# Transformer block: modulated FFN, two-branch attention mixer, Strassen-style split-precision FFN products

A Trainium2 kernel in Tile, and a series of changes to it. Each change is traced through the code, then its result is given.

The kernel runs feed-forward layers and an attention mixer over 1024 rows of width 1024, with fp32 matmul operands split into high and low F32R parts, which the feed-forward layers multiply in three matmuls. In `ffn`, each `Matrix` forms a Strassen-style product from seven block products, accumulating in PSUM banks of tags `pa` and `pb` and moving results to the 13 `q` slots. `half1_blocks` is a generator that prepares the operand blocks T1 to T4 and B22 a step at a time between matrix products. In the mixer, `av` transposes attention weights in pairs of blocks and accumulates high and low passes into one bank `pav` per call. Data dependencies and slot releases order the engines, and `tc.issue_after` adds chosen same-engine orderings.

## The inputs

The reference program's inputs, by name, type and shape:

~~~text
x: float32 [1, 1024, 1024]
c: float32 [1, 1024]
w_ada: float32 [1, 1024, 9216]
b_ada: float32 [1, 9216]
norm_pre: float32 [1, 3, 1024]
norm_post: float32 [1, 3, 1024]
ffn1_w_gate: float32 [1, 1024, 2816]
ffn1_w_up: float32 [1, 1024, 2816]
ffn1_w_down: float32 [1, 2816, 1024]
w_in: float32 [1, 1024, 5120]
da_lambda_q1: float32 [1, 64]
da_lambda_k1: float32 [1, 64]
da_lambda_q2: float32 [1, 64]
da_lambda_k2: float32 [1, 64]
da_subln: float32 [1, 128]
w_branch_sb: float32 [1, 512, 1024]
w_branch_da: float32 [1, 512, 1024]
w_out: float32 [1, 1024, 1024]
ffn2_w_gate: float32 [1, 1024, 2816]
ffn2_w_up: float32 [1, 1024, 2816]
ffn2_w_down: float32 [1, 2816, 1024]
~~~

## The kernel

This version passes the check below. Parts that the changes do not touch are left out, as marked.

~~~python
import math
from contextlib import ExitStack
import numpy as np
import concourse.bacc as bacc
import concourse.bass as bass
import concourse.tile as tile
from concourse import mybir
from concourse.bass_utils import run_bass_kernel_spmd
from concourse.masks import make_identity
F32 = mybir.dt.float32
F32R = mybir.dt.float32r
BF16 = mybir.dt.bfloat16
AF = mybir.ActivationFunctionType
ALU = mybir.AluOpType
PSUM = bass.MemoryType.PSUM
DRAM = bass.MemoryType.DRAM
P = 128
D = 1024
S = 1024
NK = D // P
NT = S // P
HALF = 512
DFF = 2816
NFF = DFF // P
EPS = 1e-6
NEG = -1e30
DA_HEADS = 4
HD = 64
LAMBDA_INIT = 0.8 - 0.6 * math.exp(-0.3 * 0)
NPAIR = NFF // 2
ROWS = 4
QT = 13
NFIRST = 3
STEPS = ((6, 8, 10), (0, 3, 6, 9), (1, 3, 5, 7), (2, 6, 9), (2, 5, 8), (4, 6, 8))
STG = 6
SB = 6
WIDE = 4
EXP_LN_TABLE = 6
SCALE = 1.0 / math.sqrt(HD)
def build(ctx, tc, A, out):
    nc = tc.nc
    V, ACT, PE, POOL, SP = nc.vector, nc.scalar, nc.tensor, nc.gpsimd, nc.sync
    const = ctx.enter_context(tc.tile_pool(name="const", bufs=1))
    dram = ctx.enter_context(tc.tile_pool(name="dram", bufs=1, space=DRAM))
    upool = ctx.enter_context(tc.tile_pool(name="upool", bufs=1))
    wpool = ctx.enter_context(tc.tile_pool(name="wpool", bufs=1))
    extra = {}
    mpool = ctx.enter_context(tc.tile_pool(name="mpool", bufs=1))
    ident = const.tile([P, P], F32, name="ident")
    make_identity(nc, ident)
    ones = const.tile([P, P], F32, name="ones")
    V.memset(ones, 1.0)
    colsT = const.tile([P, 128], F32, name="colsT")
    badaT, npreT, npostT = colsT[:, :72], colsT[:, 72:96], colsT[:, 96:120]
    few = const.tile([P, 24], F32, name="few")
# ... lines 56 to 58 left out
    const.tile([P, 24], F32, name="spare")
    h_dram = [dram.tile([NT, P, D], F32, name=f"h_dram{i}") for i in range(2)]
    def bank_bufs(tag):
        return {"bufs": 6} if tag == "pa" else {}
    c_dram = dram.tile([1, D], F32, name="c_dram")
    def mod_sum(w, c, col, add, scale=1.0):
        return V.tensor_tensor_reduce(out=w, in0=w, in1=c, scale=scale, scalar=add, op0=ALU.mult, op1=ALU.add, accum_out=col)
    def mod_col(mp, j, c, add, scale=None, t=None):
        if t is None:
            t = const.tile([P, NK], F32, name=f"modcol{j}")
        for k in range(NK):
            w = mp.tile([P, D], F32, name="wada", tag="row", bufs=ROWS - 1)
# ... lines 71 to 74 left out
    def pre_cols(i):
        return badaT[:, (3 * i + 1) * NK:(3 * i + 2) * NK], npreT[:, i * NK:(i + 1) * NK]
    def post_cols(i):
        return badaT[:, (3 * i + 2) * NK:(3 * i + 3) * NK], npostT[:, i * NK:(i + 1) * NK]
    def prepare_pre(i):
        add, scale = pre_cols(i)
        return V.scalar_tensor_tensor(add, add, 1.0, scale, ALU.add, ALU.mult)
# ... lines 82 to 88 left out
    def silu_c(mp):
        c = mp.tile([P, D], F32, name="csil", tag="csil")
        SP.dma_start(c, c_dram.broadcast_to([P, D]))
        return c
    def mods(mp, i, c):
        b = yield from mod_col(mp, 3 * i, c, badaT[:, 3 * i * NK:(3 * i + 1) * NK])
        a = yield from mod_col(mp, 3 * i + 1, c, *pre_cols(i))
        ab[i] = a, b
    def mod_gate(mp, i, c):
        wide = mp.tile([P, 32], F32, name=f"gcol{i}", tag="gcol", bufs=1)
        V.memset(wide, 0.0)
        yield from mod_col(mp, 3 * i + 2, c, *post_cols(i), t=wide[:, :NK])
        turned = mp.tile([P, 32], F32, name=f"grow{i}", tag="growT", bufs=1)
        V.transpose(turned, wide)
        row = dram.tile([1, D], F32, name=f"g_dram{i}")
# ... lines 104 to 110 left out
    def split(src, pool=None, tag="ws", bufs=4, eng=V):
        raw = wpool.tile([P, D], F32, name="raw", tag="raw", bufs=2)
        SP.dma_start(raw, src)
        h = (pool or wpool).tile([P, D], F32R, name="wsH", tag=tag + "H", bufs=bufs)
        l = (pool or wpool).tile([P, D], F32R, name="wsL", tag=tag + "L", bufs=bufs)
        made[:] = ACT.copy(h, raw).ins, eng.tensor_sub(l, raw, h.bitcast(F32)).ins
        return h, l
    def rstd_of(src, parts=1):
        junk = mpool.tile([P, D + 64], BF16, name="junk", tag="junk", bufs=1)
        ss = mpool.tile([P, 2], F32, name="ss", tag="ss", bufs=4)
# ... lines 121 to 125 left out
        sq = mpool.tile([P, 1], F32, name="sq", tag="sq", bufs=4)
        ACT.activation(sq, ss[:, 0:1], AF.Sqrt, bias=eps)
        r = mpool.tile([P, 1], F32, name="rs", tag="rs", bufs=4)
        V.reciprocal(r, sq)
        return r
    def u_tile(c, k, half):
        pool = upool if half == 0 else extra["u1"]
        return pool.tile([P, HALF], F32R, name=f"u{c}{k}_{half}", tag=f"u{c}{k}_{half}")
    U, kept = {}, {}
    def pre_norm(src, eng=V):
        r = rstd_of(src)
        if eng is ACT:
            ACT.mul(src, src, r)
        else:
            eng.tensor_scalar_mul(src, src, r)
    def modulate(mp, ps, k, half, ab, mtag="u32", bufs=3, eng=V):
        a, b = ab
        u32 = mp.tile([P, HALF], F32, name="u32", tag=mtag, bufs=bufs)
        ACT.activation(u32, ps, AF.Identity, bias=b[:, k:k + 1], scale=a[:, k:k + 1])
        H, L = u_tile("H", k, half), u_tile("L", k, half)
# ... lines 146 to 148 left out
    def transposed(psum, hn, k, half, tag):
        ps = psum.tile([P, HALF], F32, name="tps", tag=tag, **bank_bufs(tag))
        for q in range(4):
            PE.transpose(ps[:, q * P:(q + 1) * P], hn[4 * half + q][:, k * P:(k + 1) * P], ident)
        return ps
    def transpose_half(mp, psum, hn, half, ab, ks=range(NK), tag="gu", **kw):
        for k in ks:
            modulate(mp, transposed(psum, hn, k, half, tag), k, half, ab, **kw)
            yield
    def mm3(ps, pairs):
        n = len(pairs)
        for i, ((aH, aL), (bH, bL)) in enumerate(pairs):
            PE.matmul(ps, aH, bH, start=i == 0, stop=False)
            PE.matmul(ps, aH, bL, start=False, stop=False)
            PE.matmul(ps, aL, bH, start=False, stop=i == n - 1)
    def wproj(ps, w, half):
        H, L = w
        mm3(ps, [((H[:, k * P:(k + 1) * P], L[:, k * P:(k + 1) * P]), U[k, half]) for k in range(NK)])
    def rstds(pool, srcs):
        n = len(srcs)
        ss = pool.tile([P, 4], F32, name="ss4", tag="ss4", bufs=2)
        for j, src in enumerate(srcs):
            junk = mpool.tile([P, D + 64], BF16, name="junk", tag="junk", bufs=1)
            ACT.activation(junk[:, :D], src, AF.Square, scale=1.0 / 32.0, accum_out=ss[:, j:j + 1])
            yield
        sq = pool.tile([P, 4], F32, name="sq4", tag="sq4", bufs=2)
        ACT.activation(sq[:, :n], ss[:, :n], AF.Sqrt, bias=eps)
        r = pool.tile([P, 4], F32, name="rs4", tag="rs4", bufs=2)
        V.reciprocal(r[:, :n], sq[:, :n])
        return r
    def post_norm_tile(y, g, res, dst, parts=1, tail=False):
        r = rstd_of(y, parts)
        cuts = [slice(0, HALF), slice(HALF, D)] if tail else [slice(0, D)]
# ... lines 182 to 186 left out
    def halves(pool, src, tag, bufs, w=HALF, eng=V):
        h = pool.tile([P, w], F32R, name=tag + "H", tag=tag + "H", bufs=bufs)
        l = pool.tile([P, w], F32R, name=tag + "L", tag=tag + "L", bufs=bufs)
# ... lines 190 to 194 left out
    def take_first(hn, q):
        return V.tensor_sub(hn[q][:, :HALF], hn[4 + q][:, :HALF], hn[q][:, :HALF])
    def half1_blocks(pools, fp, psum, hn, abi, tag, taken=None):
        a, b = abi
        def operands(pool, names):
            for n in names:
                TB[n] = [[pool.tile([P, HALF], F32R, name=f"{n}{hl}", tag=f"{n}{hl}", bufs=4) for _ in range(4)] for hl in "HL"]
        operands(pools[0], ("T2", "B22", "T1"))
        if taken is not hn:
            for q in range(4):
                take_first(hn, q)
        def tile(n):
            return fp.tile([P, HALF], F32, name=n, tag="q", bufs=QT)
        def put(n, j, t):
            h, l = TB[n]
            h, l = h[j], l[j]
            ACT.copy(h, t)
            V.tensor_sub(l, t, h.bitcast(F32))
        def block(n, k, half, scale, bias, tag):
            t = tile(n)
            ACT.activation(t, transposed(psum, hn, k, half, tag), AF.Identity, bias=bias, scale=scale)
            return t
        b22, t2, early = [], [], set()
        for j in range(4):
            t1 = block("t1", j, 0, a[:, j:j + 1], 0.0, "pa")
            b22.append(block("b22", j + 4, 1, a[:, j + 4:j + 5], b[:, j + 4:j + 5], tag))
            t2.append(tile("t2"))
            V.tensor_sub(t2[j], b22[j], t1)
            put("T2", j, t2[j])
            put("T1", j, t1)
            if j in kept:
                V.tensor_sub(t2[j], kept.pop(j), t2[j])
                early.add(j)
            yield
        yield
        operands(pools[1], ("T3", "T4"))
        for j in range(4):
            put("B22", j, b22[j])
        for j in range(4):
            if j not in early:
                H21, L21 = (t.bitcast(F32) for t in U[j + 4, 0])
                V.tensor_sub(t2[j], H21, t2[j])
                V.tensor_add(t2[j], t2[j], L21)
            put("T4", j, t2[j])
        yield
        for j in range(4):
            t3 = block("t3", j, 1, a[:, j:j + 1], b[:, j:j + 1], tag)
            V.tensor_sub(t3, b22[j], t3)
            put("T3", j, t3)
        yield
    TB = {}
    def first_half(n, j):
        return U[j, 0] if n == "B11" else U[j + 4, 0]
    def product(ps, w, bs, first, blocks=range(4)):
        H, L = w
        for k in blocks:
            ks = slice(k * P, (k + 1) * P)
            bH, bL = bs(k)
            PE.matmul(ps, H[:, ks], bH, start=first and k == 0, stop=False, skip_group_check=not first)
            PE.matmul(ps, H[:, ks], bL, start=False, stop=False, skip_group_check=not first)
            PE.matmul(ps, L[:, ks], bH, start=False, stop=k == 3, skip_group_check=not first)
    class Matrix:
        def __init__(self, fp, psum, src, gate):
            self.fp, self.psum, self.src, self.gate = fp, psum, src, gate
            self.c, self.w, self.parts = {}, None, None
        def load(self, raw=None, **kw):
            wH, wL = self.raw_halves(self.src[:, 0:2], raw, **kw)
            self.w = {"A11": (wH[:, :HALF], wL[:, :HALF]), "A12": (wH[:, HALF:], wL[:, HALF:])}
        def raw_halves(self, src, raw, **kw):
            if raw is None:
                raw = wpool.tile([P, 2, HALF], F32, name="raw", tag="raw", bufs=2)
                SP.dma_start(raw, src)
            self.r1 = raw
            return halves(wpool, raw.rearrange("p a b -> p (a b)"), "ws", 4, D, **kw)
        def sums(self, late, again, tag="s"):
            r1 = self.r1
            if again:
                pool, t = (wpool, "raw") if tag == "s" else (late, "r0")
                r1 = pool.tile([P, 2, HALF], F32, name="raw", tag=t, bufs=2)
                SP.dma_start(r1, self.src[:, 0:2])
            r2 = self.r2 = self.fp.tile([P, 2, HALF], F32, name="raw2", tag="raw2", bufs=2)
            SP.dma_start(r2, self.src[:, 2:4])
            s21 = late.tile([P, 2, HALF], F32, name="s21", tag=tag, bufs=4)
            self.s34 = s34 = late.tile([P, 2, HALF], F32, name="s34", tag=tag, bufs=4)
            V.tensor_add(s21[:, 1], r2[:, 0], r2[:, 1])
            V.tensor_sub(s21[:, 0], s21[:, 1], r1[:, 0])
            H = wpool.tile([P, D], F32R, name="wsH", tag="wsH", bufs=4)
            L = wpool.tile([P, D], F32R, name="wsL", tag="wsL", bufs=4)
# ... lines 283 to 291 left out
        def sums34(self):
            H, L = halves(wpool, self.s34.rearrange("p a b -> p (a b)"), "ws", 4, D)
            self.w["S3"], self.w["S4"] = (H[:, :HALF], L[:, :HALF]), (H[:, HALF:], L[:, HALF:])
        def last(self):
            self.w["A22"] = halves(wpool, self.r2[:, 1], "ws", 4, D)
        def q(self):
            return self.fp.tile([P, HALF], F32, name="q", tag="q", bufs=QT)
        def out(self, n, src):
            if self.gate is None:
                t = src if n != "C21" else self.q()
                ACT.activation(t, src, AF.Silu)
            else:
                t = self.gate.c[n]
                self.product = V.tensor_mul(t, src, t)
            self.c[n] = t
        def start_parts(self):
            self.bank = self.psum.tile([P, HALF], F32, name="bank", tag="pa", bufs=6)
            for k in range(4):
                product(self.bank, self.w["A11"], lambda k: first_half("B11", k), True, (k,))
                if k == 3 and not self.held:
                    self.copy11()
                yield
            tag, bufs = self.second
            b = self.psum.tile([P, HALF], F32, name="bank2", tag=tag, bufs=bufs)
            for k in range(4):
                product(b, self.w["A12"], lambda k: first_half("B21", k), True, (k,))
                if k < 3:
                    yield
            if self.c11 is None:
                self.copy11()
            V.tensor_add(self.c11, b, self.c11)
            self.out("C11", self.c11)
        def copy11(self):
            self.c11 = self.q()
            return ACT.copy(self.c11, self.bank)
        second, held, c11 = ("pb", 1), False, None
        def part(self, n=1):
            if self.parts is None:
                if self.w is None:
                    self.load()
                self.parts = self.start_parts()
            for _ in range(n):
                next(self.parts, None)
        def start(self):
            self.part(8)
        def p6(self):
            product(self.bank, self.w["S2"], block_of("T2"), False)
            self.c12 = self.q()
            ACT.copy(self.c12, self.bank)
        def p5(self):
            self.b = self.psum.tile([P, HALF], F32, name="bank2", tag="pb", bufs=1)
            product(self.b, self.w["S1"], block_of("T1"), True)
            self.c22 = self.q()
            self.copied = ACT.copy(self.c22, self.b)
        def p7(self):
            product(self.bank, self.w["S3"], block_of("T3"), False)
            self.added = V.tensor_add(self.c22, self.bank, self.c22)
            self.out("C22", self.c22)
        def p3(self):
            product(self.b, self.w["S4"], block_of("B22"), False)
            V.tensor_add(self.c12, self.b, self.c12)
            self.out("C12", self.c12)
        def p4(self):
            product(self.bank, self.w["A22"], block_of("T4"), False)
            self.out("C21", self.bank)
    def block_of(n):
        H, L = TB[n]
        return lambda k: (H[k], L[k])
# ... lines 360 to 399 left out
    def hidden(late, c, hs, hd):
        a11, a12, a21, a22 = hs["C11"], hs["C21"], hs["C12"], hs["C22"]
        s21 = late.tile([P, 2, HALF], F32, name="s21", tag="s", bufs=4)
        s34 = late.tile([P, 2, HALF], F32, name="s34", tag="s", bufs=4)
# ... lines 404 to 407 left out
        for n, t in (("A11", a11), ("A12", a12), ("A22", a22)):
            hd[n, c] = dram.tile([P, HALF], F32, name=f"hd_{n}_{c}_{len(hd)}")
# ... lines 410 to 412 left out
    def store_queue(c):
        return POOL if c == NPAIR - 1 else SP
    def both(hd, n0, n1, c, t):
        d = dram.tile([P, 2, HALF], F32, name=f"d_{n0}_{c}")
        hd[n0, c], hd[n1, c] = d[:, 0], d[:, 1]
        store_queue(c).dma_start(d, t)
    def down_sums(fp, late, src, c, hd):
        r1 = wpool.tile([P, 2, HALF], F32, name="raw", tag="raw", bufs=2)
        SP.dma_start(r1, src[:, 0:2])
        r2 = fp.tile([P, 2, HALF], F32, name="raw2", tag="raw2", bufs=2)
        SP.dma_start(r2, src[:, 2:4])
        t21 = late.tile([P, 2, HALF], F32, name="t21", tag="s", bufs=4)
        t34 = late.tile([P, 2, HALF], F32, name="t34", tag="s", bufs=4)
# ... lines 426 to 429 left out
        both(hd, "T2", "T1", c, t21)
        both(hd, "T3", "T4", c, t34)
    def ffn(wg, wu, wd, start, pending, steps_fn, per_pair, steps2_fn, i, res_src, dst):
        hd = {}
        with tc.tile_pool(name="ffa", bufs=1, side="left", reuse_waits="tile") as fp, \
                tc.tile_pool(name="ffa_ps", bufs=1, space=PSUM, reuse_waits="tile") as psum:
            mats = {}
            def pair(c):
                g = Matrix(fp, psum, A[wg][c], None)
                mats[c] = g, Matrix(fp, psum, A[wu][c], g)
                return mats[c]
            first = [m for c in range(NFIRST) for m in pair(c)]
            start(fp, psum, first)
            with tc.tile_pool(name="fft", bufs=1, side="left", reuse_waits="tile") as tp, ExitStack() as more:
                pools = [tp]
                later = pending(pools, fp, psum, tag="y")
                for n, m in enumerate(first):
                    m.start()
                    if n:
                        next(later)
                with tc.tile_pool(name="ffs", bufs=1, side="left", reuse_waits="tile") as sp:
                    for m in first[:2]:
                        m.sums(sp, True, "s0")
                    for m in first[:2]:
                        m.sums34()
                pools.append(more.enter_context(tc.tile_pool(name="fft2", bufs=1, side="left", reuse_waits="tile")))
                next(later)
                for m in first[:2]:
                    m.p6()
                first[0].p5()
                for _ in later:
                    pass
                yp.close()
                with tc.tile_pool(name="late", bufs=1, side="right", reuse_waits="tile") as late:
                    steps = steps_fn(late)
                    def follow(n):
                        if n % 2 and n // 2 < NFIRST - 1:
                            hidden(late, n // 2, mats[n // 2][1].c, hd)
                        if n > 1:
                            if n % 2 == 0:
                                down_sums(fp, late, A[wd][n // 2 - 1], n // 2 - 1, hd)
                            for _ in range((per_pair(n // 2) + n % 2) // 2):
                                next(steps, None)
                    rest_first(late, first, follow)
                    for c in range(NFIRST, NPAIR):
                        for second, m in enumerate(pair(c)):
                            if second:
                                down_sums(fp, late, A[wd][c], c, hd)
                            m.start()
                            def between(m=m, c=c):
                                with tc.issue_after(m.summed.ins):
                                    hidden(late, c - 1, mats[c - 1][1].c, hd)
                                    if c == NFIRST + 1:
                                        down_sums(fp, late, A[wd][NFIRST - 1], NFIRST - 1, hd)
# ... lines 484 to 491 left out
        with tc.tile_pool(name="ffb0", bufs=1, side="left", reuse_waits="tile") as np_, \
                tc.tile_pool(name="ffb", bufs=1, side="left", reuse_waits="tile") as fp, \
                tc.tile_pool(name="nrm", bufs=1, side="left", reuse_waits="tile") as nrm, \
                tc.tile_pool(name="ffb_ps", bufs=4, space=PSUM, reuse_waits="tile") as psum:
            grow = np_.tile([P, D], F32, name="grow", tag="grow")
# ... lines 497 to 501 left out
            B = {"B11": 0, "B21": 2, "B22": 3}
            loads = []
            after[:] = [loads]
            def raw(n, c, cols=slice(0, HALF)):
                t = fp.tile([P, HALF], F32, name="stg", tag="stg", bufs=STG)[:, cols]
                loads.append(SP.dma_start(t, (A[wd][c][:, B[n]] if n in B else hd[n, c])[:, cols]))
                return t
            def mm(ps, s, t, ts, first, last, check, part=(0, 1, 2)):
                (sH, sL), (tH, tL) = s, t
                for n, (a, b) in enumerate(((sH, tH), (sH, tL), (sL, tH))):
                    if n in part:
                        PE.matmul(ps, a[:, ts], b, start=first and n == 0, stop=last and n == 2, skip_group_check=not check)
# ... lines 514 to 517 left out
            def finish(t):
                res = np_.tile([P, D], F32, name="res", tag="res", bufs=res_bufs)
# ... lines 520 to 524 left out
            def finish_all(ts):
                res, late = {}, []
                def load_res(t):
                    res[t] = np_.tile([P, D], F32, name="res", tag="res", bufs=res_bufs)
                    SP.dma_start(res[t], res_src(t))
                def moved():
                    with tc.issue_after(loads[-1].ins):
                        while late:
                            late.pop(0)()
# ... lines 534 to 555 left out
            for p, (sn, tn, bk) in enumerate((("A11", "B11", "A"), ("A12", "B21", "B"), ("S2", "T2", "A"), ("S1", "T1", "B"),
                                              ("S4", "B22", "B"), ("S3", "T3", "A"), ("A22", "T4", "A"))):
                if p in (0, 1, 3):
                    banks[bk] = [psum.tile([P, HALF], F32, name="bank" + bk, tag="p" + bk) for _ in range(4)]
# ... lines 560 to 576 left out
                        def block(c, s, t, ms=range(4), **kw):
                            for m in ms:
                                mm(bank[m], s, t, slice(m * P, (m + 1) * P), fresh and c == 0, c == NPAIR - 1, fresh, **kw)
# ... lines 580 to 599 left out
                    def ordered(c, f):
                        with ExitStack() as ahead:
                            for ins in () if c == 0 else copies[:2] if c < 3 else copies:
                                ahead.enter_context(tc.issue_after(ins))
                            return f()
                    def left(c):
                        cols = slice(0, HALF) if c < WIDE else slice(0, 256)
                        s = halves(fp, raw(sn, c, cols), "sb", SB, cols.stop)
                        return s, halves(fp, raw(tn, c), "tb", NPAIR)
                    def right(c):
                        return halves(fp, raw(sn, c, slice(256, HALF)), "sb", SB, 256)
                    def unit(c, ms, s, off):
                        ordered(max(c, 1), lambda: next(due, None))
                        for m in ms:
                            mm(bank[m], s, ts[c], slice(m * P - off, (m + 1) * P - off), False, c == NPAIR - 1, False)
# ... lines 615 to 671 left out
    def open_y():
        ypool[:] = [yp.enter_context(tc.tile_pool(name="ypool", bufs=1, side="right", reuse_waits="tile"))]
    def y_tile(t):
        return ypool[0].tile([P, D], F32, name=f"y{t}", tag=f"y{t}")
    open_y()
    xt = []
    def load_x(t):
        xt.append(y_tile(t))
        SP.dma_start(xt[t], A["x"][t * P:(t + 1) * P, :])
    def start0(fp, psum, mats):
        with tc.tile_pool(name="ff0", bufs=1, side="left", reuse_waits="tile") as sp:
            start0_(sp, fp, psum, mats)
    def start0_(sp, fp, psum, mats):
        ccol = sp.tile([P, NK], F32, name="ccol", tag="ccol")
# ... lines 686 to 693 left out
        def queue(engine, f, *args, **kw):
            with tc.issue_after(queued[engine]) if engine in queued else ExitStack():
                i = f(*args, **kw)
            queued[engine] = i.ins
            return i
        def on_v(f, *args, **kw):
            return queue("V", f, *args, **kw)
        def on_a(f, *args, **kw):
            return queue("A", f, *args, **kw)
        c = sp.tile([P, D], F32, name="csil", tag="csil")
        spread = []
        for h in range(2):
            ps = psum.tile([P, HALF], F32, name="cps", tag="pa", bufs=6)
# ... lines 707 to 709 left out
        acol = const.tile([P, NK], F32, name="acol0")
        bcol = const.tile([P, NK], F32, name="bcol0")
        ab[0] = acol, bcol
        rows, raws = {}, {}
        def load_row(j):
            rows[j] = sp.tile([P, D], F32, name="w0", tag="row", bufs=10)
            SP.dma_start(rows[j], A["wada"][j])
        def load_raw(i):
            raws[i] = sp.tile([P, 2, HALF], F32, name="raw0", tag="raw0", bufs=4)
            SP.dma_start(raws[i], mats[i].src[:, 0:2])
# ... lines 720 to 726 left out
        def shift(k):
            return on_v(mod_sum, rows[k], c, bcol[:, k:k + 1], badaT[:, k:k + 1])
        def scale(k):
            add, mul = pre_cols(0)
            return on_v(mod_sum, rows[NK + k], c, acol[:, k:k + 1], add[:, k:k + 1], mul[:, k:k + 1])
        ss = sp.tile([P, NT], F32, name="ss8", tag="ss8")
        sq = sp.tile([P, NT], F32, name="sq8", tag="sq8")
        rs = sp.tile([P, NT], F32, name="rs8", tag="rs8")
        def square(t):
            junk = mpool.tile([P, D + 64], BF16, name="junk", tag="junk", bufs=1)
            on_a(ACT.activation, junk[:, :D], xt[t], AF.Square, scale=1.0 / 32.0, accum_out=ss[:, t:t + 1])
        def root(t0, t1):
            on_a(ACT.activation, sq[:, t0:t1], ss[:, t0:t1], AF.Sqrt, bias=eps)
        def inverse(t0, t1):
            on_v(V.reciprocal, rs[:, t0:t1], sq[:, t0:t1])
        def normed(t, engine):
            if engine is ACT:
                on_a(ACT.mul, xt[t], xt[t], rs[:, t:t + 1])
            else:
                on_v(V.tensor_scalar_mul, xt[t], xt[t], rs[:, t:t + 1])
        def weights(m, raw):
            H, L = (wpool.tile([P, D], F32R, name="ws" + n, tag="ws" + n, bufs=4) for n in "HL")
            m.r1 = raw
            m.w = {n: (H[:, i * HALF:(i + 1) * HALF], L[:, i * HALF:(i + 1) * HALF]) for i, n in enumerate(("A11", "A12"))}
            flat = raw.rearrange("p a b -> p (a b)")
            on_a(ACT.copy, H, flat)
            return lambda: on_v(V.tensor_sub, L, flat, H.bitcast(F32))
        for m in mats[1:3]:
            m.second = "pa", 6
        for m in mats[:4]:
            m.held = True
        for t in range(4):
            square(t)
# ... lines 760 to 767 left out
            else:
                normed(t, ACT)
        low = weights(mats[0], raws[0])
        shift(0)
        scale(0)
        ps = transposed(psum, xt, 0, 0, "y")
        for k in range(NK):
            pool, tag, bufs = (sp, "u32", 3) if k < 4 else (fp, "q", QT)
            u32 = pool.tile([P, HALF], F32, name="u32", tag=tag, bufs=bufs)
            on_a(ACT.activation, u32, ps, AF.Identity, bias=bcol[:, k:k + 1], scale=acol[:, k:k + 1])
            if k + 1 < NK:
                ps = transposed(psum, xt, k + 1, 0, "y")
            H, L = u_tile("H", k, 0), u_tile("L", k, 0)
# ... lines 781 to 814 left out
            if k == 3:
                load_raw(3)
            for i, m in enumerate(mats[:3]):
                if k < 4 and i <= k:
                    m.part(k + 1 if i == k else 1)
                elif k >= 4:
                    m.part()
        inverse(7, 8)
        normed(7, V)
        low = weights(mats[3], raws[3])
        for q in (1, 2, 3, 0):
            on_v(take_first, xt, q)
        low()
        mats[3].part(4)
        started.append(queued["V"])
        SP.dma_start(c_dram, c[0:1, :])
    def start_half(fp, psum, mats):
        pass
    def pending0(pools, fp, psum, tag):
        return half1_blocks(pools, fp, psum, xt, ab[0], tag, xt)
    def steps1(mp):
        with tc.issue_after(started[0]):
            prepare_cols()
        c = silu_c(mp)
        yield from mod_gate(mp, 0, c)
        yield from mods(mp, 1, c)
        yield from mod_gate(mp, 1, c)
    def steps1b(mp):
        yield from mods(mp, 2, silu_c(mp))
    def steps2(mp):
        yield from mod_gate(mp, 2, silu_c(mp))
    def no_steps(mp):
        yield
# ... lines 848 to 852 left out
def mixer(e):
# ... lines 854 to 858 left out
    V, ACT, PE, POOL, SP = nc.vector, nc.scalar, nc.tensor, nc.gpsimd, nc.sync
    split, mm3, wproj, ident = n.split, n.mm3, n.wproj, n.ident
    g_d = dram.tile([2, NK, P, S], F32, name="g_d")
    y_d = dram.tile([2, 2, 2, P, 2, HALF], F32, name="y_d")
    stack0, stack = ExitStack(), ExitStack()
    n.extra["u1"] = stack0.enter_context(tc.tile_pool(name="u1", bufs=1, side="left", reuse_waits="tile"))
    with tc.tile_pool(name="mixa", bufs=1, side="left", reuse_waits="tile") as pa, \
            tc.tile_pool(name="mix_ps", bufs=2, space=PSUM, reuse_waits="tile") as psum, stack:
        lo, hi = slice(0, HD), slice(HD, P)
        class Job:
            def __init__(self, srcs):
                self.srcs = srcs
                self.order = (0, 1)
                self.w = None
                self.it = None
            def load(self):
                if self.w is None:
                    self.w = [split(s) for s in self.srcs]
            def step(self):
                if self.it is None:
                    self.load()
                    self.it = self.run()
                return next(self.it, self) is not self
# ... lines 882 to 891 left out
            def columns(self, half):
                ps = psum.tile([P, HALF], F32, name="pps", tag="gu")
                H, L = self.w[0]
                yield from self.product(ps, [((H[:, k * P:(k + 1) * P], L[:, k * P:(k + 1) * P]), U[k, half]) for k in range(NK)])
                return ps
            def run(self):
                for half in self.order:
                    yield from self.half(half)
                    yield
        class QJob(Job):
            def __init__(self, block, scale):
                super().__init__([A["win"][block]])
                self.scale = scale
            def half(self, half):
                if half == 0:
                    self.out = pa.tile([P, 2, S], F32R, name="q", tag="q", bufs=2)
# ... lines 908 to 913 left out
        class KJob(Job):
            def __init__(self, block):
                super().__init__([A["win"][block]])
            def half(self, half):
                if half == 0:
                    self.out = (pa.tile([P, 2, S], F32R, name="kd", tag="kd", bufs=2),
                                pa.tile([P, 2, S], F32R, name="kl", tag="kl", bufs=2))
# ... lines 921 to 928 left out
        class GateJob(Job):
            def __init__(self, gi, c):
                super().__init__([A["win"][24 + gi * 8 + c]])
                self.dst = g_d[gi, c]
            def half(self, half):
                ps = yield from self.columns(half)
                gt = pa.tile([P, HALF], F32, name="gt", tag="gt", bufs=2)
                ACT.copy(gt, ps)
                SP.dma_start(self.dst[:, half * HALF:(half + 1) * HALF], gt)
        class VJob(Job):
            def __init__(self, branch, c):
                super().__init__([A["wv"][branch, c, kh] for kh in range(2)])
                self.sb = branch == 0
            def half(self, half):
                if half == 0:
                    self.out = pa.tile([P, NT, 4, 2, HD] if self.sb else [P, NT, 2, 256], F32R, name="v", tag="v")
                v = self.out
                for t in range(4 * half, 4 * half + 4):
                    ts = slice((t % 4) * P, (t % 4 + 1) * P)
                    ps = psum.tile([P, HALF], F32, name="vps", tag="z", bufs=3)[:, :256]
# ... lines 949 to 956 left out
                    H, L = (v[:, t, :, 0], v[:, t, :, 1]) if self.sb else (v[:, t, 0], v[:, t, 1])
# ... lines 958 to 967 left out
        def advance(n):
            if n > 0 and keep[0]:
                with tc.issue_after(last_pe[0].ins):
                    advance_(n)
            else:
                advance_(n)
# ... lines 974 to 982 left out
        def qk(q, k, i, qb, c0, c1):
            z = psum.tile([P, HALF], F32, name="z", tag="z", bufs=3)[:, :c1 - c0]
            qs = slice(qb * P, (qb + 1) * P)
            kd, kl = k
            PE.matmul(z, q[:, i, qs], kd[:, i, c0:c1], start=True, stop=False)
            last_pe[0] = PE.matmul(z, q[:, i, qs], kl[:, i, c0:c1], start=False, stop=True)
            return z
        def pieces(qb):
            L = (qb + 1) * P
            return L, [(c0, min(c0 + HALF, L)) for c0 in range(0, L, HALF)]
        hook = [None]
        def av(w0, w1, j, fill):
            def transpose(g):
                ps = psum.tile([P, 2, 256], F32, name="trp", tag="tr", bufs=2)
                for i in range(2):
                    kb = 2 * g + i
                    ks = slice(kb * P, (kb + 1) * P)
                    if kb <= 2 * j:
                        PE.transpose(ps[:, i, :P], w0[:, ks], ident)
                    last_pe[0] = PE.transpose(ps[:, i, P:] if kb <= 2 * j else ps[:, i, :P], w1[:, ks], ident)
                tH = mp.tile([P, 2, 256], F32R, name="tH", tag="tH", bufs=3)
                tL = mp.tile([P, 2, 256], F32R, name="tL", tag="tL", bufs=3)
                ps, h, l = (t.rearrange("p a b -> p (a b)")[:, :HALF if g < j else 3 * P] for t in (ps, tH, tL))
                ACT.copy(h, ps)
                last_low[0] = V.tensor_sub(l, ps, h.bitcast(F32)).ins
                return tH, tL
            def group(low, g, t):
                for i in range(2):
                    kb = 2 * g + i
                    half = kb == 2 * j + 1
                    qs = slice(P, 256) if half else slice(0, 256)
                    mms(low, kb, t[:, i, :P] if half else t[:, i], qs, kb == 2 * j and not low, kb == 1 and low == 1)
            def hooked():
                if hook[0] is not None:
                    hook[0]()
                    hook[0] = None
            nxt = transpose(j)
            mms = yield
            if j == 0:
                hooked()
            for g in range(j, -1, -1):
                tH, tL = nxt
                if g > 0:
                    nxt = transpose(g - 1)
                    if g == 1:
                        hooked()
                fill(2)
                group(0, g, tH)
                if g < j:
                    group(1, g + 1, low)
                low = tL
            group(1, 0, low)
        def run_av(it, mms):
            try:
                it.send(mms)
            except StopIteration:
                pass
        def y_dst(branch, k, rows, j):
            return y_d[branch, j // 2, k // 2, rows, k % 2, (j % 2) * 256:(j % 2 + 1) * 256]
        def sb_weights(hp, par, j, q, k, fill):
            ws = []
            for qb in (2 * j, 2 * j + 1):
                L, cuts = pieces(qb)
                be = mp.tile([P, S], F32, name="be", tag="wa", bufs=4)
                f = mp.tile([P, S], F32, name="f", tag="wb", bufs=2)
                for c0, c1 in cuts:
                    z = qk(q, k, par, qb, c0, c1)
                    if c1 == L:
                        PE.matmul(z[:, c1 - P - c0:], identb, mask_sb, start=False, stop=True, skip_group_check=True)
                    ACT.activation(be[:, c0:c1], z, AF.Sigmoid)
                    last_act[0] = ACT.activation(f[:, c0:c1], z, AF.Sigmoid, scale=-1.0)
                    fill(1)
                yield
                for c0, c1 in cuts[::-1]:
                    fr = f[:, c0:c1][:, ::-1]
                    with tc.issue_after(last_low[0]) if last_low[0] is not None else ExitStack():
                        V.tensor_tensor_scan(fr, fr, fr, 1.0 if c1 == L else f[:, c1:c1 + 1], ALU.mult, ALU.bypass)
                    e = min(c1, L - 1)
                    V.tensor_mul(be[:, c0:e], be[:, c0:e], f[:, c0 + 1:e + 1])
                ws.append(be)
            yield ws
        def sb_out(hp, par, j, it, vt, fill):
            h = 2 * hp + par
            pav = psum.tile([P, HALF], F32, name="pav", tag="av", bufs=1)
            def mms(low, kb, w, qs, first, last):
                PE.matmul(pav[:, qs], vt[:, kb, h % 4].rearrange("p a d -> p (a d)"), w, start=first, stop=last)
            run_av(it, mms)
            y = mp.tile([P, 256], F32, name="ysb", tag="y32", bufs=2)
            ACT.copy(y[:HD], pav[hi, :256])
            V.tensor_add(y[:HD], pav[lo, :256], y[:HD])
            SP.dma_start(y_dst(0, hp, (lo, hi)[par], j), y[:HD])
        def da_weights(h, j, q, k, fill):
            slope = 2.0 ** (-8.0 * (h + 1) / DA_HEADS)
            ws = []
            for qb in (2 * j, 2 * j + 1):
                L, cuts = pieces(qb)
                es, rs = [], []
                for m in range(2):
                    ex = mp.tile([P, S], F32, name="ex", tag="wa" if m == 0 else "wb", bufs=4 if m == 0 else 2)
                    mx = mp.tile([P, 2], F32, name="mx", tag="mx", bufs=4)
# ... lines 1083 to 1087 left out
                    nm = mp.tile([P, 1], F32, name="nm", tag="nm", bufs=4)
# ... lines 1089 to 1091 left out
                    sm = mp.tile([P, 1], F32, name="sm", tag="sm", bufs=4)
                    ACT.activation(ex[:, :L], ex[:, :L], AF.Exp, bias=nm, scale=slope, accum_out=sm)
                    r = mp.tile([P, 1], F32, name="r", tag="r", bufs=4)
# ... lines 1095 to 1097 left out
                r2 = mp.tile([P, 1], F32, name="r2", tag="r2", bufs=4)
# ... lines 1099 to 1103 left out
        def da_out(h, j, it, vt, fill):
            pav = psum.tile([P, HALF], F32, name="pav", tag="av", bufs=1)
            o = pav[:, :256]
            def mms(low, kb, w, qs, first, last):
                cs = slice((h % 2) * P, (h % 2 + 1) * P)
                last_pe[0] = PE.matmul(o[:, qs], vt[:, kb, 0, cs], w, start=first, stop=last)
                if not low:
                    PE.matmul(o[:, qs], vt[:, kb, 1, cs], w, start=False, stop=False)
            run_av(it, mms)
            ms = mp.tile([P, 280], F32, name="ms", tag="ms", bufs=1)[:, :256]
            y = mp.tile([P, 256], F32, name="yda", tag="y32", bufs=2)
# ... lines 1115 to 1117 left out
            pn = psum.tile([P, HALF], F32, name="pn", tag="z", bufs=3)[:, :256]
            PE.matmul(pn, n.ones, ms, start=True, stop=True)
            V.tensor_scalar(ms, pn, 1.0 / P, EPS, ALU.mult, ALU.add)
            ln = mp.tile([P, 256], F32, name="ln", tag="ln", bufs=1)
# ... lines 1122 to 1129 left out
        def qk_jobs(u):
            if u < 4:
                return QJob(u, SCALE), KJob(4 + u)
            h = u - 4
            slope = 2.0 ** (-8.0 * (h + 1) / DA_HEADS)
            return QJob(12 + h, SCALE / slope), KJob(16 + h)
# ... lines 1136 to 1150 left out
        mp = stack.enter_context(tc.tile_pool(name="mixb", bufs=1, side="right", reuse_waits="tile"))
        identb = mp.tile([P, P], BF16, name="identb")
        V.tensor_copy(identb, ident)
        mask_sb = mp.tile([P, P], BF16, name="mask_sb")
        SP.dma_start(mask_sb, A["mask_sb"])
        dist = mp.tile([P, S], F32, name="dist")
        SP.dma_start(dist, A["dist"])
        subT = mp.tile([P, 16], F32, name="subT")[:, :1]
        SP.dma_start(subT, A["subT"])
        subs = mp.tile([P, 1], F32, name="subs")
        V.tensor_scalar_mul(subs, subT, 1.0 - LAMBDA_INIT)
        lam = mp.tile([P, 1], F32, name="lam")
        e2 = []
        for i in range(2):
            lq = mp.tile([P, HD], F32, name=f"lq{i}", tag="lq", bufs=2)
            SP.dma_start(lq, A[f"lq{i + 1}"].broadcast_to([P, HD]))
            lk = mp.tile([P, HD], F32, name=f"lk{i}", tag="lk", bufs=2)
            SP.dma_start(lk, A[f"lk{i + 1}"].broadcast_to([P, HD]))
            V.tensor_mul(lq, lq, lk)
            d = mp.tile([P, 1], F32, name=f"ld{i}")
            V.reduce_sum(d, lq, axis=mybir.AxisListType.X)
            ex = mp.tile([P, 1], F32, name=f"le{i}")
# ... lines 1173 to 1182 left out
        for u in range(8):
# ... lines 1184 to 1204 left out
            def fill(n):
                seen[0] += n * wt[si]
                advance(max(0, min(total, int(total * seen[0] / points)) - done[0]))
            q, k = cur[0].out, cur[1].out
            if u == 7:
                y0 = [pa.tile([P, 2, 2, HALF], F32, name="y0", tag=t, bufs=2) for t in ("q", "kd")]
# ... lines 1211 to 1254 left out
        def y_halves(src, br, kp):
            row = []
            for i in range(2):
                H, L = n.u_tile("H", br * 4 + kp * 2 + i, 1), n.u_tile("L", br * 4 + kp * 2 + i, 1)
# ... lines 1259 to 1264 left out
    with stack0, tc.tile_pool(name="mrg", bufs=1, side="left", reuse_waits="tile") as mp, \
            tc.tile_pool(name="mrg_ps", bufs=4, space=PSUM, reuse_waits="tile") as psum:
        hn = []
        grow = mp.tile([P, D], F32, name="grow1", tag="grow")
        SP.dma_start(grow, n.gates[1])
        for half in range(2):
# ... lines 1271 to 1276 left out
            with behind:
                for br in range(2 * half):
                    row = []
                    for kp in range(2):
                        raw = mp.tile([P, 2, HALF], F32, name="yraw", tag="yraw", bufs=2)
# ... lines 1282 to 1285 left out
            for c2 in range(NK // 2):
                wb = [split(A[w][c2]) for w in ("wbs", "wbd")]
                for ci in range(2):
                    c = 2 * c2 + ci
                    parts = []
                    for br in range(2):
                        wH, wL = wb[br]
                        gt = mp.tile([P, HALF], F32, name="gt2", tag="gt2", bufs=4)
# ... lines 1294 to 1296 left out
                        ps = psum.tile([P, HALF], F32, name="bps", tag="gu")
# ... lines 1298 to 1302 left out
                    mH = mp.tile([P, HALF], F32R, name="mH", tag=f"mH{c}")
                    mL = mp.tile([P, HALF], F32R, name="mL", tag=f"mL{c}")
# ... lines 1305 to 1308 left out
            for q in range(2):
# ... lines 1310 to 1315 left out
                for t in range(4):
                    ts = slice(t * P, (t + 1) * P)
                    ps = psum.tile([P, HALF], F32, name="ops", tag="y")
# ... lines 1319 to 1322 left out
                    if q == 1:
                        tt = 4 * half + t
                        res = mp.tile([P, D], F32, name="res2", tag="res2", bufs=2)
# ... lines 1326 to 1340 left out
    def cols(w, n):
        k, m = w.shape
        return f(w.reshape(k // P, P, m // n, n).transpose(2, 1, 0, 3).reshape(m // n, P, (k // P) * n))
# ... lines 1344 to 1366 left out
def kernel(**inputs):
# ... lines 1368 to 1370 left out
    A = {}
    for name, a in arrays.items():
        A[name] = nc.dram_tensor("in_" + name, a.shape, mybir.dt.from_np(a.dtype), kind="ExternalInput").ap()
    o = nc.dram_tensor("out_0", (S, D), F32, kind="ExternalOutput").ap()
# ... lines 1375 to 1380 left out
~~~

## The check

Each version is built for the chip and then run in the instruction-level simulator with its race detector on. The run must end, and the outputs must be finite and agree with the reference within bounds. A version can fail by a data race (a PSUM bank conflict among them), a semaphore race, a deadlock, NaN or inf, wrong values, a read of memory that it has not written, or a refusal by the build. The simulator fills memory that was never written with NaN and refuses most reads of bytes that still belong to an earlier tile. Tile gives a tile its slot at its first write; tiles of one tag take their slots in the order in which the code first writes them, while other ready work may be reordered; a deadlock over slots is found when the kernel is built.

## Change 1, to the kernel above

~~~diff
--- before.py
+++ after.py
@@ -235,6 +235,8 @@
                 H21, L21 = (t.bitcast(F32) for t in U[j + 4, 0])
                 V.tensor_sub(t2[j], H21, t2[j])
                 V.tensor_add(t2[j], t2[j], L21)
+            if j == 0:
+                yield
             put("T4", j, t2[j])
         yield
         for j in range(4):
@@ -319,12 +321,16 @@
                     yield
             if self.c11 is None:
                 self.copy11()
+            if self.later == "add":
+                yield
             V.tensor_add(self.c11, b, self.c11)
+            if self.later == "out":
+                yield
             self.out("C11", self.c11)
         def copy11(self):
             self.c11 = self.q()
             return ACT.copy(self.c11, self.bank)
-        second, held, c11 = ("pb", 1), False, None
+        second, held, c11, later = ("pb", 1), False, None, None
         def part(self, n=1):
             if self.parts is None:
                 if self.w is None:
@@ -444,7 +450,8 @@
                 pools = [tp]
                 later = pending(pools, fp, psum, tag="y")
                 for n, m in enumerate(first):
-                    m.start()
+                    with tc.issue_after(started[0]) if m.later else ExitStack():
+                        m.start()
                     if n:
                         next(later)
                 with tc.tile_pool(name="ffs", bufs=1, side="left", reuse_waits="tile") as sp:
@@ -457,6 +464,8 @@
                 for m in first[:2]:
                     m.p6()
                 first[0].p5()
+                with tc.issue_after(first[0].copied.ins):
+                    next(later)
                 for _ in later:
                     pass
                 yp.close()
@@ -755,6 +764,8 @@
             m.second = "pa", 6
         for m in mats[:4]:
             m.held = True
+        for m, later in zip(mats, ("add", "out", "add")):
+            m.later = later
         for t in range(4):
             square(t)
             root(t, t + 1)
@@ -825,6 +836,7 @@
         for q in (1, 2, 3, 0):
             on_v(take_first, xt, q)
         low()
+        on_a(ACT.activation, warm, eps, AF.Silu)
         mats[3].part(4)
         started.append(queued["V"])
         SP.dma_start(c_dram, c[0:1, :])
~~~

The change defers the `c11` add or the `out` step of the first three matrices, warms Silu, adds a `yield` before `T4` block 0, and orders the following `half1_blocks` step behind `first[0].copied`. Two things are to be checked: whether the `pa` and `pb` banks held by deferred adds free before later tiles need them, and whether `c22` in `p5` gets a `q` slot without waiting on instructions ordered after `copied`.

Tag `pa` has 6 slots. After `start0_` they hold `bank` of matrices 0 to 3 and `bank2` of matrices 1 and 2. Matrix 1 is "out", so its add already stands before its `yield` and frees a slot for the first `t1` transpose; matrix 2 adds in its `m.start()`, ahead of the second. Matrix 0 adds its `pb` bank at n = 0, and the next `pb` tile comes at n = 3. The banks free in time.

Tag `q` has QT = 13 slots. The new `yield` stops before `put("T4", j, t2[j])` at j = 0, so 4 `b22`, 4 `t2`, 3 gate `C11` and, after `p6`, 2 `c12` tiles fill all 13. In `p5`, `c22` is the fourteenth. `b22` is last read with `t3`, a later `q` tile; `C11` and `c12` wait for `hidden` and `p3`, past `p5`.

Every T4 `ACT.copy(h, t)` is traced inside `tc.issue_after(first[0].copied.ins)`. So `copied` waits for a slot, the slot for a T4 copy, and that copy for `copied`: a deadlock.

Verdict: it deadlocks.

Result: the version deadlocked.

~~~text
DeadlockException: Deadlock detected!
Tile raw_1063 (needed by I-1064, InstDMACopy from kernel.py::427) is waiting for a slot of tag 'raw' (without tag= or offset=, a tile's tag is its name) of pool 'wpool' (bufs=2); all of that tag's slots are held by raw_859, raw_997.
Tile q_754 (needed by I-755, InstTensorCopy from kernel.py::351) is waiting for a slot of tag 'q' (without tag= or offset=, a tile's tag is its name) of pool 'ffa' (bufs=13); all of that tag's slots are held by b22_474, b22_497, b22_535, b22_592, q_347, q_374, q_568, q_725, q_739, t2_481, t2_504, t2_542, t2_599.
Tile wsH_855 (needed by I-857, InstTensorCopy from kernel.py::192) is waiting for a slot of tag 'wsH' (without tag= or offset=, a tile's tag is its name) of pool 'wpool' (bufs=4); all of that tag's slots are held by wsH_669, wsH_677, wsH_681, wsH_808.
[cut]
~~~

## Change 2, to the kernel above

~~~diff
--- before.py
+++ after.py
@@ -1009,9 +1009,9 @@
             def group(low, g, t):
                 for i in range(2):
                     kb = 2 * g + i
-                    half = kb == 2 * j + 1
-                    qs = slice(P, 256) if half else slice(0, 256)
-                    mms(low, kb, t[:, i, :P] if half else t[:, i], qs, kb == 2 * j and not low, kb == 1 and low == 1)
+                    last = kb == 2 * j + 1
+                    qs = slice(P, 256) if last else slice(0, 256)
+                    mms(low, kb, t[:, i, :P] if last else t[:, i], qs, kb == 0 and not low, last and low == 1)
             def hooked():
                 if hook[0] is not None:
                     hook[0]()
~~~

The change makes `group` in `av` pass `start` at `kb == 0` of the high pass and `stop` at `kb == 2 * j + 1` of the low pass, renaming `half` to `last`. Two things are to be checked: whether the first matmul issued into `pav` carries `start` for every `j`, and whether the matmul carrying `stop` is the last one issued into `pav`.

`av` walks `for g in range(j, -1, -1)`, so the high pass issues kb = 2j and 2j + 1 first and reaches kb = 0 only at g = 0. For j = 0 these coincide. For j = 1 the first matmul into `pav` is kb = 2 with `start` false, and `start` is set on the third `mms` call. Every `pav` takes the single slot of tag "av", so the bank still holds the sums and written-bits of an earlier `pav`. The Trainium skill's PSUM page states that a matmul without `first_mm` adds where the bit is set, so kb = 2 reads bytes of the earlier tile. A chip would be harmed too: kb = 0 then overwrites columns 0:256 and drops what was summed before it.

`stop` falls on kb = 2j + 1 of `group(1, j, low)`, issued for j >= 1 during g = j - 1, while `group(1, 0, low)` still adds kb = 0 and 1 afterwards. This second fault lies later in issue order than the missing `start`, so the read of the earlier `pav` is met first.

Verdict: it reads memory that it has not written, or goes out of bounds.

Result: the version read memory that it had not written, or went out of bounds.

~~~text
RuntimeError: Attempt to read data for psum tensor pav_6650 (id: 141) accessed memory that's potentially conflicting with
  - pav_6588 (line 1066, 
~~~

## Change 3, to the kernel above

~~~diff
--- before.py
+++ after.py
@@ -228,14 +228,19 @@
             yield
         yield
         operands(pools[1], ("T3", "T4"))
+        if 0 in early:
+            put("T4", 0, t2[0])
         for j in range(4):
             put("B22", j, b22[j])
+        if early:
+            yield
         for j in range(4):
             if j not in early:
                 H21, L21 = (t.bitcast(F32) for t in U[j + 4, 0])
                 V.tensor_sub(t2[j], H21, t2[j])
                 V.tensor_add(t2[j], t2[j], L21)
-            put("T4", j, t2[j])
+            if j > 0 or j not in early:
+                put("T4", j, t2[j])
         yield
         for j in range(4):
             t3 = block("t3", j, 1, a[:, j:j + 1], b[:, j:j + 1], tag)
@@ -319,12 +324,16 @@
                     yield
             if self.c11 is None:
                 self.copy11()
+            if self.later == "add":
+                yield
             V.tensor_add(self.c11, b, self.c11)
+            if self.later == "out":
+                yield
             self.out("C11", self.c11)
         def copy11(self):
             self.c11 = self.q()
             return ACT.copy(self.c11, self.bank)
-        second, held, c11 = ("pb", 1), False, None
+        second, held, c11, later = ("pb", 1), False, None, None
         def part(self, n=1):
             if self.parts is None:
                 if self.w is None:
@@ -444,7 +453,8 @@
                 pools = [tp]
                 later = pending(pools, fp, psum, tag="y")
                 for n, m in enumerate(first):
-                    m.start()
+                    with tc.issue_after(started[0]) if m.later else ExitStack():
+                        m.start()
                     if n:
                         next(later)
                 with tc.tile_pool(name="ffs", bufs=1, side="left", reuse_waits="tile") as sp:
@@ -457,6 +467,8 @@
                 for m in first[:2]:
                     m.p6()
                 first[0].p5()
+                with tc.issue_after(first[0].copied.ins) if start is start0 else ExitStack():
+                    next(later)
                 for _ in later:
                     pass
                 yp.close()
@@ -755,6 +767,8 @@
             m.second = "pa", 6
         for m in mats[:4]:
             m.held = True
+        for m, later in zip(mats, ("add", "out", "add")):
+            m.later = later
         for t in range(4):
             square(t)
             root(t, t + 1)
@@ -825,6 +839,7 @@
         for q in (1, 2, 3, 0):
             on_v(take_first, xt, q)
         low()
+        on_a(ACT.activation, warm, eps, AF.Silu)
         mats[3].part(4)
         started.append(queued["V"])
         SP.dma_start(c_dram, c[0:1, :])
@@ -1004,19 +1019,19 @@
                 tL = mp.tile([P, 2, 256], F32R, name="tL", tag="tL", bufs=3)
                 ps, h, l = (t.rearrange("p a b -> p (a b)")[:, :HALF if g < j else 3 * P] for t in (ps, tH, tL))
                 ACT.copy(h, ps)
-                last_low[0] = V.tensor_sub(l, ps, h.bitcast(F32)).ins
+                V.tensor_sub(l, ps, h.bitcast(F32))
                 return tH, tL
             def group(low, g, t):
                 for i in range(2):
                     kb = 2 * g + i
-                    half = kb == 2 * j + 1
-                    qs = slice(P, 256) if half else slice(0, 256)
-                    mms(low, kb, t[:, i, :P] if half else t[:, i], qs, kb == 2 * j and not low, kb == 1 and low == 1)
+                    last = kb == 2 * j + 1
+                    qs = slice(P, 256) if last else slice(0, 256)
+                    mms(low, kb, t[:, i, :P] if last else t[:, i], qs, kb == 0 and not low, last and low == 1)
             def hooked():
                 if hook[0] is not None:
                     hook[0]()
                     hook[0] = None
-            nxt = transpose(j)
+            nxt = transpose(0)
             mms = yield
             if j == 0:
                 hooked()
~~~

The change defers `c11` work of the first three matrices, moves `T4` block 0 ahead of `B22`, and in `av` transposes group 0 first with new `start`/`stop` conditions and no `last_low` update. Two things are to be checked: whether `c22` in `p5` finds a free `q` slot before `copied`, and whether `group` receives the matching transposed tile and issues `start` first under the loop's order.

Where block 0 is early, `put("T4", 0, t2[0])` stands before the B22 puts, in the `next(later)` that precedes `p6`, and nothing places it behind `copied`. Tag `q` has 13 slots: 4 `b22`, the 3 remaining `t2`, 3 gate `C11` and 2 `c12` make 12, and `c22` takes the thirteenth. With `early` empty no `yield` is added, and all four T4 puts fall in that step. This place holds.

`nxt = transpose(0)` feeds the first trip of `for g in range(j, -1, -1)`, so for j >= 1 `group(0, j, tH)` multiplies pair j of `vt` by the weights of pair 0. That is a value fault, visible only when outputs are compared.

The first matmul of that group is kb = 2j, while `start` is set only at kb == 0, so it enters `pav` without `start`. All `pav` tiles share the one slot of tag "av"; by the Trainium skill's PSUM page such a matmul adds where earlier matmuls left the bit set. It reads bytes of an earlier `pav`, and execution breaks there before any comparison.

Verdict: it reads memory that it has not written, or goes out of bounds.

Result: the version read memory that it had not written, or went out of bounds.

~~~text
RuntimeError: Attempt to read data for psum tensor pav_6652 (id: 141) accessed memory that's potentially conflicting with
  - pav_6589 (line 1081, 
~~~

## Change 4, to the kernel above

~~~diff
--- before.py
+++ after.py
@@ -209,7 +209,7 @@
             h, l = TB[n]
             h, l = h[j], l[j]
             ACT.copy(h, t)
-            V.tensor_sub(l, t, h.bitcast(F32))
+            return V.tensor_sub(l, t, h.bitcast(F32)).ins
         def block(n, k, half, scale, bias, tag):
             t = tile(n)
             ACT.activation(t, transposed(psum, hn, k, half, tag), AF.Identity, bias=bias, scale=scale)
@@ -228,14 +228,19 @@
             yield
         yield
         operands(pools[1], ("T3", "T4"))
+        freed = put("T4", 0, t2[0]) if 0 in early else None
         for j in range(4):
-            put("B22", j, b22[j])
+            with tc.issue_after(freed) if early and j > 1 else ExitStack():
+                put("B22", j, b22[j])
+        if early:
+            yield
         for j in range(4):
             if j not in early:
                 H21, L21 = (t.bitcast(F32) for t in U[j + 4, 0])
                 V.tensor_sub(t2[j], H21, t2[j])
                 V.tensor_add(t2[j], t2[j], L21)
-            put("T4", j, t2[j])
+            if j > 0 or j not in early:
+                put("T4", j, t2[j])
         yield
         for j in range(4):
             t3 = block("t3", j, 1, a[:, j:j + 1], b[:, j:j + 1], tag)
@@ -319,12 +324,16 @@
                     yield
             if self.c11 is None:
                 self.copy11()
+            if self.later == "add":
+                yield
             V.tensor_add(self.c11, b, self.c11)
+            if self.later == "out":
+                yield
             self.out("C11", self.c11)
         def copy11(self):
             self.c11 = self.q()
             return ACT.copy(self.c11, self.bank)
-        second, held, c11 = ("pb", 1), False, None
+        second, held, c11, later = ("pb", 1), False, None, None
         def part(self, n=1):
             if self.parts is None:
                 if self.w is None:
@@ -444,7 +453,8 @@
                 pools = [tp]
                 later = pending(pools, fp, psum, tag="y")
                 for n, m in enumerate(first):
-                    m.start()
+                    with tc.issue_after(started[0]) if m.later else ExitStack():
+                        m.start()
                     if n:
                         next(later)
                 with tc.tile_pool(name="ffs", bufs=1, side="left", reuse_waits="tile") as sp:
@@ -457,6 +467,8 @@
                 for m in first[:2]:
                     m.p6()
                 first[0].p5()
+                with tc.issue_after(first[0].copied.ins) if start is start0 else ExitStack():
+                    next(later)
                 for _ in later:
                     pass
                 yp.close()
@@ -755,6 +767,8 @@
             m.second = "pa", 6
         for m in mats[:4]:
             m.held = True
+        for m, later in zip(mats, ("add", "out", "add")):
+            m.later = later
         for t in range(4):
             square(t)
             root(t, t + 1)
@@ -825,6 +839,7 @@
         for q in (1, 2, 3, 0):
             on_v(take_first, xt, q)
         low()
+        on_a(ACT.activation, warm, eps, AF.Silu)
         mats[3].part(4)
         started.append(queued["V"])
         SP.dma_start(c_dram, c[0:1, :])
@@ -1020,18 +1035,18 @@
             mms = yield
             if j == 0:
                 hooked()
-            for g in range(j, -1, -1):
+            for g in range(j + 1):
                 tH, tL = nxt
-                if g > 0:
-                    nxt = transpose(g - 1)
-                    if g == 1:
+                if g < j:
+                    nxt = transpose(g + 1)
+                    if g == j - 1:
                         hooked()
                 fill(2)
                 group(0, g, tH)
-                if g < j:
-                    group(1, g + 1, low)
+                if g:
+                    group(1, g - 1, low)
                 low = tL
-            group(1, 0, low)
+            group(1, j, low)
         def run_av(it, mms):
             try:
                 it.send(mms)
@@ -1053,12 +1068,9 @@
                     last_act[0] = ACT.activation(f[:, c0:c1], z, AF.Sigmoid, scale=-1.0)
                     fill(1)
                 yield
-                for c0, c1 in cuts[::-1]:
-                    fr = f[:, c0:c1][:, ::-1]
-                    with tc.issue_after(last_low[0]) if last_low[0] is not None else ExitStack():
-                        V.tensor_tensor_scan(fr, fr, fr, 1.0 if c1 == L else f[:, c1:c1 + 1], ALU.mult, ALU.bypass)
-                    e = min(c1, L - 1)
-                    V.tensor_mul(be[:, c0:e], be[:, c0:e], f[:, c0 + 1:e + 1])
+                fr = f[:, :L][:, ::-1]
+                V.tensor_tensor_scan(fr, fr, fr, 1.0, ALU.mult, ALU.bypass)
+                V.tensor_mul(be[:, :L - 1], be[:, :L - 1], f[:, 1:L])
                 ws.append(be)
             yield ws
         def sb_out(hp, par, j, it, vt, fill):
~~~

The change defers early `c11` work, moves `T4` block 0 ahead of `B22`, makes `av` walk groups upward, and scans `f` in one piece. Two things are to be checked: whether the tile from `transpose(j)` and the `start`/`stop` conditions in `group` match the order of the loop, and whether `c22` in `p5` gets a `q` slot without waiting on work ordered after `copied`.

`nxt = transpose(j)` is unchanged, while the loop is now `for g in range(j + 1)`. For j >= 1 the first call is `group(0, 0, tH)` with the tile of pair j. Its first matmul is kb = 0, where `kb == 2 * j and not low` is false, so `pav` is entered without `start`. All `pav` tiles use the single slot of tag "av". An earlier `pav` left written-bits there, and by the Trainium skill's PSUM page the matmul adds onto that data: it reads bytes of the earlier tile. A chip would also lose sums, since `start` at kb = 2j, in the last high group, overwrites columns 0:256.

The next `mms` call, kb = 1, holds a second fault: it reads 256 columns of `t[:, 1]`, but `transpose(j)` filled only `3 * P` of 512. Kb = 0 is issued before it, so `pav` is met first.

The early T4 put frees one `t2`, leaving 12 of the 13 `q` slots held before `c22`. `tc.issue_after(freed)` ties B22 puts to that put, not to `copied`, so this place holds.

Verdict: it reads memory that it has not written, or goes out of bounds.

Result: the version read memory that it had not written, or went out of bounds.

~~~text
RuntimeError: Attempt to read data for psum tensor pav_6649 (id: 141) accessed memory that's potentially conflicting with
  - pav_6589 (line 1078, 
~~~

## Change 5, to the kernel above

~~~diff
--- before.py
+++ after.py
@@ -228,14 +228,19 @@
             yield
         yield
         operands(pools[1], ("T3", "T4"))
+        if 0 in early:
+            put("T4", 0, t2[0])
         for j in range(4):
             put("B22", j, b22[j])
+        if early:
+            yield
         for j in range(4):
             if j not in early:
                 H21, L21 = (t.bitcast(F32) for t in U[j + 4, 0])
                 V.tensor_sub(t2[j], H21, t2[j])
                 V.tensor_add(t2[j], t2[j], L21)
-            put("T4", j, t2[j])
+            if j > 0 or j not in early:
+                put("T4", j, t2[j])
         yield
         for j in range(4):
             t3 = block("t3", j, 1, a[:, j:j + 1], b[:, j:j + 1], tag)
@@ -319,12 +324,16 @@
                     yield
             if self.c11 is None:
                 self.copy11()
+            if self.later == "add":
+                yield
             V.tensor_add(self.c11, b, self.c11)
+            if self.later == "out":
+                yield
             self.out("C11", self.c11)
         def copy11(self):
             self.c11 = self.q()
             return ACT.copy(self.c11, self.bank)
-        second, held, c11 = ("pb", 1), False, None
+        second, held, c11, later = ("pb", 1), False, None, None
         def part(self, n=1):
             if self.parts is None:
                 if self.w is None:
@@ -444,7 +453,8 @@
                 pools = [tp]
                 later = pending(pools, fp, psum, tag="y")
                 for n, m in enumerate(first):
-                    m.start()
+                    with tc.issue_after(started[0]) if m.later else ExitStack():
+                        m.start()
                     if n:
                         next(later)
                 with tc.tile_pool(name="ffs", bufs=1, side="left", reuse_waits="tile") as sp:
@@ -457,6 +467,8 @@
                 for m in first[:2]:
                     m.p6()
                 first[0].p5()
+                with tc.issue_after(first[0].copied.ins) if start is start0 else ExitStack():
+                    next(later)
                 for _ in later:
                     pass
                 yp.close()
@@ -755,6 +767,8 @@
             m.second = "pa", 6
         for m in mats[:4]:
             m.held = True
+        for m, later in zip(mats, ("add", "out", "add")):
+            m.later = later
         for t in range(4):
             square(t)
             root(t, t + 1)
@@ -825,6 +839,7 @@
         for q in (1, 2, 3, 0):
             on_v(take_first, xt, q)
         low()
+        on_a(ACT.activation, warm, eps, AF.Silu)
         mats[3].part(4)
         started.append(queued["V"])
         SP.dma_start(c_dram, c[0:1, :])
~~~

The change defers the `c11` add or the `out` step of the first three matrices, warms Silu, puts early `T4` block 0 before `B22`, and orders the remaining `T4` puts behind `first[0].copied`. Two things are to be checked: whether `c22` in `p5` gets a `q` slot from work not ordered after `copied`, and whether `pa` and `pb` banks held by deferred adds free before later tiles need them.

Before `first[0].p5()` the 13 slots of tag `q` serve 4 `b22`, 4 `t2`, 3 gate `C11` tiles and 2 `c12` from `p6`. With block 0 early, `put("T4", 0, t2[0])` stands ahead of the added `yield`, in the `next(later)` before `p6`, so no edge to `copied` covers it. It is the last read of `t2[0]`; 12 slots stay held and `c22` takes the thirteenth. T4 blocks 1 to 3 follow `copied` and free three slots for `t3`. With `early` empty the `yield` is skipped and all four T4 puts fall in that step.

Tag `pa` has 6 slots: after `start0_`, `bank` of matrices 0 to 3 and `bank2` of 1 and 2. Matrix 1 is "out", so its add precedes its `yield` and its slot serves the first `t1` transpose; matrix 2 adds at n = 2, before the second. `bank` of matrices 4 and 5 take those two slots. Matrix 0 adds its `pb` bank at n = 0, and matrix 3 asks for `pb` at n = 3. `started[0]` is the `V.tensor_sub` of `low()`, which reads no bank.

Verdict: it passes the check.

Result: the version passed the check.

## Change 6, on top of change 5

~~~diff
--- before.py
+++ after.py
@@ -239,8 +239,7 @@
                 H21, L21 = (t.bitcast(F32) for t in U[j + 4, 0])
                 V.tensor_sub(t2[j], H21, t2[j])
                 V.tensor_add(t2[j], t2[j], L21)
-            if j > 0 or j not in early:
-                put("T4", j, t2[j])
+            put("T4", j, t2[j])
         yield
         for j in range(4):
             t3 = block("t3", j, 1, a[:, j:j + 1], b[:, j:j + 1], tag)
~~~

The change drops the condition on the later `T4` put, so block 0 is put again from `t2[0]` when it was already put early. Two things are to be checked: whether the last read of `t2[0]` leaves a `q` slot for `c22` before `first[0].copied`, and whether the second write of `T4` block 0 leaves the values that `p4` needs.

In the version it starts from, the early `put("T4", 0, t2[0])` is the last read of `t2[0]`. Now the loop behind `if early:` and its `yield` puts block 0 again, so `t2[0]` stays live with `t2[1]` to `t2[3]`. That loop is traced by the `next(later)` inside `tc.issue_after(first[0].copied.ins)`, which places each of its `ACT.copy(h, t)` behind `copied`.

Tag `q` has 13 slots: 4 `b22`, 4 `t2`, 3 gate `C11` and 2 `c12` from `p6` fill them, and `c22` in `p5` is the fourteenth. `b22` frees after `t3`, a later `q` tile; `C11` and `c12` wait for `hidden` and `p3`, past `p5`. So `copied` waits for a slot, the slot for a T4 copy out of `t2`, and that copy for `copied`: a deadlock.

The second write itself keeps the values. `TB["T4"]` gives the same `h` and `l` tiles, `t2[0]` is not written between the two puts, and `p4` would read after both. Only the longer life of `t2[0]` does the harm.

Verdict: it deadlocks.

Result: the version deadlocked.

~~~text
DeadlockException: Deadlock detected!
Tile raw_1065 (needed by I-1066, InstDMACopy from kernel.py::429) is waiting for a slot of tag 'raw' (without tag= or offset=, a tile's tag is its name) of pool 'wpool' (bufs=2); all of that tag's slots are held by raw_861, raw_999.
Tile tps_777 (needed by I-778, InstMatmult from kernel.py::152) is waiting for a slot of tag 'y' of pool 'ffa_ps' (bufs=1); all of that tag's slots are held by tps_767.
Tile bank2_842 (needed by I-843, InstMatmult from kernel.py::257) is waiting for a slot of tag 'pb' of pool 'ffa_ps' (bufs=1); all of that tag's slots are held by bank2_743.
[cut]
~~~
